# A change to a kernel

A Trainium2 kernel in Tile for eight cores. Each change is traced through the code before it is run; then its result is given, and at the end why.

## The inputs

From the reference program:

~~~python
D_MODEL = 1024
BATCH = 1
SEQ = 1024
DEPTH = 1
N_ATTN_HEADS = 8
ATTN_HEAD_DIM = 64
N_KV_GROUPS = 2
Q_LORA_RANK = 256
N_IDX_HEADS = 8
IDX_HEAD_DIM = 64
TOPK_MAX = 256
Q_BLOCK = 128
N_BUCKETS = 32
MAX_DISTANCE = 128
N_REC_HEADS = 4
REC_HEAD_DIM = 128
CHUNK = 64
FFN_HIDDEN = -(-8 * D_MODEL // (3 * 256)) * 256
ATTN_WIDTH = N_ATTN_HEADS * ATTN_HEAD_DIM
KV_WIDTH = N_KV_GROUPS * ATTN_HEAD_DIM
IDX_Q_WIDTH = N_IDX_HEADS * IDX_HEAD_DIM
REC_WIDTH = N_REC_HEADS * REC_HEAD_DIM
IN_SPLITS = [Q_LORA_RANK, KV_WIDTH, KV_WIDTH, IDX_HEAD_DIM, N_IDX_HEADS,
             REC_WIDTH, REC_WIDTH, REC_WIDTH, REC_WIDTH, 2 * D_MODEL]
IN_WIDTH = sum(IN_SPLITS)
IN_POINTS = [int(p) for p in np.cumsum(IN_SPLITS)[:-1]]
EPS = 1e-6
kernel_name = "hybrid_dsa_hgrn2_gated_block"
_drawn_inputs = setup_float32
def setup_float32(seed: int = 0) -> dict:
    key = jax.random.key(0)
    ks = jax.random.split(key, 20)
    f32 = jnp.float32
    def w(k, shape, fan_in):
        return jax.random.normal(k, shape, f32) * (fan_in ** -0.5)
    def gain(k, shape):
        return 1.0 + 0.02 * jax.random.normal(k, shape, f32)
    return {
        "x": jax.random.normal(ks[0], (BATCH, SEQ, D_MODEL), f32),
        "c": jax.random.normal(ks[1], (BATCH, D_MODEL), f32),
        "w_ada": w(ks[2], (DEPTH, D_MODEL, 6 * D_MODEL), D_MODEL),
        "b_ada": 0.02 * jax.random.normal(ks[3], (DEPTH, 6 * D_MODEL), f32),
        "norm1_w": gain(ks[4], (DEPTH, D_MODEL)),
        "w_in": w(ks[5], (DEPTH, D_MODEL, IN_WIDTH), D_MODEL),
        "q_norm_w": gain(ks[6], (DEPTH, Q_LORA_RANK)),
        "w_uq": w(ks[7], (DEPTH, Q_LORA_RANK, ATTN_WIDTH), Q_LORA_RANK),
        "w_uq_idx": w(ks[8], (DEPTH, Q_LORA_RANK, IDX_Q_WIDTH), Q_LORA_RANK),
        "rel_bias": 0.5 * jax.random.normal(ks[9], (N_BUCKETS, N_ATTN_HEADS), f32),
        "lb_logits": 0.5 * jax.random.normal(ks[10], (DEPTH + 1, REC_WIDTH), f32),
        "rec_norm_w": gain(ks[11], (DEPTH, REC_HEAD_DIM)),
        "w_branch_attn": w(ks[12], (DEPTH, ATTN_WIDTH, D_MODEL), ATTN_WIDTH),
        "w_branch_rec": w(ks[13], (DEPTH, REC_WIDTH, D_MODEL), REC_WIDTH),
        "w_out": w(ks[14], (DEPTH, D_MODEL, D_MODEL), D_MODEL),
        "norm2_w": gain(ks[15], (DEPTH, D_MODEL)),
        "w_ffn_gate": w(ks[16], (DEPTH, D_MODEL, FFN_HIDDEN), D_MODEL),
        "w_ffn_up": w(ks[17], (DEPTH, D_MODEL, FFN_HIDDEN), D_MODEL),
        "w_ffn_down": w(ks[18], (DEPTH, FFN_HIDDEN, D_MODEL), FFN_HIDDEN),
        "final_norm_w": gain(ks[19], (D_MODEL,)),
    }
def setup_float32(seed=0):
    import zlib
    import numpy as np
    out = dict(_drawn_inputs(seed))
    spreads = {}
    factors = {'norm1_w': 5.87,
     'q_norm_w': 8.0,
     'lb_logits': 5.801,
     'rec_norm_w': 8.0,
     'norm2_w': 15.811,
     'final_norm_w': 7.777,
     'rel_bias': 6.254}
    for name, (base, spread) in spreads.items():
        noise = np.random.default_rng([zlib.crc32(name.encode()), seed]).standard_normal(out[name].shape)
        drawn = base * np.exp(spread * noise) if base else spread * noise
        out[name] = __import__('jax').numpy.asarray(drawn.astype(out[name].dtype))
    for name, factor in factors.items():
        out[name] = (out[name] * factor).astype(out[name].dtype)
    return out
def setup_inputs():
    return {k: jnp.asarray(v).astype(jnp.bfloat16) for k, v in setup_float32(0).items()}
~~~

## The kernel

This version passes the check below. Parts that the changes do not touch are left out, as marked.

~~~python
import math
import numpy as np
import concourse.bass as bass
from concourse import mybir
from concourse.replica_groups import get_cc_xor_peer_info
BF = mybir.dt.bfloat16
F16 = mybir.dt.float16
F32 = mybir.dt.float32
U8 = mybir.dt.uint8
ALU = mybir.AluOpType
AF = mybir.ActivationFunctionType
AX = mybir.AxisListType
P = 128
NC = 8
D = 1024
EPS = 1e-6
NEG = -1e30
HID = 2816
NBIS = 9
BIG = 2.0 ** 100
GROUPS = [list(range(8))]
LN_SET = "natural_log_exp_and_others"
SILU_SET = "silu_and_others"
LEVELS = [64, 32, 16, 8, 4, 2, 1]
def input_shard_spec():
    return {"x": (None, ("core_a", "core_b", "hbm"), None)}
def t5_bucket_np(n):
    n = np.asarray(n, np.int64)
    nf = np.maximum(n, 1).astype(np.float32)
    large = 16 + (np.log(nf / np.float32(16)) / np.float32(math.log(8.0)) * np.float32(16)).astype(np.int32)
    large = np.minimum(large, 31)
    return np.where(n < 16, n, large)
# ... lines 33 to 77 left out
def kernel(tc, ins, outs):
    nc = tc.nc
    V, S, G, T, SP = nc.vector, nc.scalar, nc.gpsimd, nc.tensor, nc.sync
# ... lines 81 to 87 left out
    with ExitStack() as es:
        cp = es.enter_context(tc.sbuf_pool(name="cp", bufs=1))
# ... lines 90 to 93 left out
        ps = es.enter_context(tc.psum_pool(name="ps", bufs=1))
        dr = es.enter_context(tc.tile_pool(name="dr", bufs=1, space=bass.MemoryType.DRAM))
        bulk = []
        gate = None
        PACE = 3
        def ld(dst, src):
            i = SP.dma_start(dst, src)
            if len(bulk) >= PACE:
                tc.add_manual_dep(i.ins, bulk[-PACE].ins.name, mybir.DependencyInfo(mybir.DependencyClass.Sync, mybir.DependencyReason.DATA), reason="pace")
            if gate is not None:
                tc.add_manual_dep(i.ins, gate.ins.name, mybir.DependencyInfo(mybir.DependencyClass.Sync, mybir.DependencyReason.DATA), reason="gate")
            bulk.append(i)
        def after(i, j):
            tc.add_manual_dep(i.ins, j.ins.name, mybir.DependencyInfo(mybir.DependencyClass.NoSync, mybir.DependencyReason.DATA), reason="order")
        class Gated:
            def __init__(self, eng, ref):
                self.eng, self.ref = eng, ref
            def __getattr__(self, name):
                f = getattr(self.eng, name)
                def call(*a, **k):
                    i = f(*a, **k)
                    after(i, self.ref)
                    return i
                return call
        rows = cp.tile([P, P], BF, name="rows")
        V.memset(rows[:], 0.0)
        crow = cp.tile([8, P], BF, name="crow")
        eye = cp.tile([P, 2, P], F16, name="eye")
        S.dma_start(eye[:].rearrange("p a b -> p (a b)"), d_eye[:, :])
        S.dma_start(crow[:], ins["c"][0, :].rearrange("(k p) -> k p", p=P))
        S.preload_act_table_set(LN_SET)
        S.dma_start(rows[24:72, :], ins["b_ada"][0, :].rearrange("(k p) -> k p", p=P))
        G.dma_start(rows[8:16, :], ins["norm1_w"][0, :].rearrange("(k p) -> k p", p=P))
# ... lines 127 to 129 left out
        def wchunk(name):
            return wp.tile([P, 4096], BF, name=name, tag="w")
        pid_sp = SP.partition_id()
        pid_v = V.partition_id()
        pidt = cp.tile([P, 8], BF, name="pidt")
# ... lines 135 to 137 left out
        xs = cp.tile([P, D], BF, name="xs")
# ... lines 139 to 141 left out
        identb = cp.tile([P, P], BF, name="identb")
        V.tensor_copy(identb[:], ident)
        negb = cp.tile([P, P], BF, name="negb")
        V.tensor_scalar(negb[:], ident, NEG, None, op0=ALU.mult)
        win = ins["w_in"][0, :, :].rearrange("(k p) n -> p k n", p=P)
        wqkv = wchunk("wqkv")[:].rearrange("p (k n) -> p k n", k=8)
        wkx = cp.tile([P, 8, 72], BF, name="wkx")
        ld(wqkv[:, :, 256:512], win[:, :, 256:512])
        ld(wkx[:], win[:, :, 512:584])
        ld(wqkv[:, :, 0:256], win[:, :, 0:256])
        wuq = cp.tile([P, 2, 512], BF, name="wuq", tag="WU")
        wui = cp.tile([P, 2, 512], BF, name="wui", tag="WI")
        ld(wuq[:], ins["w_uq"][0, :, :].rearrange("(k p) n -> p k n", p=P))
        ld(wui[:], ins["w_uq_idx"][0, :, :].rearrange("(k p) n -> p k n", p=P))
        lbl = cp.tile([P, 2, 512], BF, name="lbl", tag="X2")
        ld(lbl[:], ins["lb_logits"][:, :].unsqueeze(0).to_broadcast([P, 2, 512]))
        pc = cp.tile([P, 96], F32, name="pc")
        ld(pc[:], d_pc[bass.ds(pid_sp, 1), :, :].rearrange("a p n -> (a p) n"))
        relb = cp.tile([32, 8], BF, name="relb")
        G.dma_start(relb, ins["rel_bias"][:, :])
        oh = cp.tile([32, 384], F16, name="oh")
        G.dma_start(oh[:], d_oh[:, :])
        def halves(v, src, kk):
            h = kk // 2
            ld(v[:, 0:h], src[:, 0:h])
            ld(v[:, h:kk], src[:, h:kk])
        def wcols(name, src, c0, n):
            v = wchunk(name)[:, 0:8 * n].rearrange("p (k n) -> p k n", k=8)
            halves(v, src[:, :, c0:c0 + n], 8)
            return v
        def wrows(name, src, r0, kk):
            v = wchunk(name)[:, 0:kk * 1024].rearrange("p (k n) -> p k n", k=kk)
            halves(v, src[r0:r0 + P * kk, :].rearrange("(k p) n -> p k n", p=P), kk)
            return v
        cols = cp.tile([P, 80], F32, name="cols")
        colc = ps.tile([P, 8], BF, name="colc", tag="fil")
        T.transpose(colc[:], crow[:], identb[0:8, 0:8])
        ccol = cp.tile([P, 8], F32, name="ccol")
        V.tensor_copy(ccol[:], colc[:])
        cs = cp.tile([P, 8], F32, name="cs")
        V.tensor_scalar(cs[:], ccol[:], -44.0, None, op0=ALU.max)
        S.activation(cs[:], cs[:], AF.Exp, scale=-1.0)
        S.activation(cs[:], cs[:], AF.Ln, bias=1.0)
        S.activation(cs[:], cs[:], AF.Exp, scale=-1.0)
        V.tensor_mul(cs[:], cs[:], ccol[:])
        cact = cp.tile([P, 8, 2], F16, name="cact")
        V.tensor_copy(cact[:, :, 0], cs[:])
        V.tensor_tensor(cact[:, :, 1], cs[:], cact[:, :, 0], op=ALU.subtract)
        def gather(every, mine, stream):
            with tc.collective(replica_groups=GROUPS, shared_outs=[every[:]], sems=1, stream=stream) as cc:
                (recv,) = cc.sems
                cc.remote_dma_broadcast_einops(every[:], mine[:], remote_sem=recv, repeat="R p f -> S p R f")
                cc.wait_inc(recv, 16, acquire=[every[:]])
        rot = cp.tile([P, 16, 3, P], F16, name="rot", tag="R")
        wkd = cp.tile([P, 8, 2, 64], BF, name="wkd")
        msk = cp.tile([P, D], F32, name="msk", tag="A")
        G.iota(msk[:], [[1, D]], base=0, channel_multiplier=0, allow_small_or_imprecise_dtypes=True)
        pmA = ps.tile([P, 2, 2], F32, name="pmA", tag="sm")
# ... lines 200 to 202 left out
        mmA = cp.tile([P, 2], F32, name="mmA")
        mmA_i = V.tensor_reduce(mmA[:], pmA[:], axis=AX.X, op=ALU.add)
        modA = cp.tile([P, 8, 2], F32, name="modA")
# ... lines 206 to 210 left out
        def gather_mod(both, ref):
            mine = cp.tile([P, 4], F32, name="mineB")
            after(G.tensor_tensor(mine[:], both[:, :, 0], both[:, :, 1], op=ALU.add), ref)
            every = cp.tile([P, 8, 4], F32, name="modB")
            gather(every, mine[:], "B")
            return every
        colp = ps.tile([P, P], BF, name="colp", tag="sm")
        T.transpose(colp[:], rows[:], identb[:])
        cols_i = V.tensor_copy(cols[:], colp[:, 0:80])
        def warm(n, pool, tag, ref):
            w = pool.tile([P, 512], F32, name="warm", tag=tag)
            for _ in range(n):
                after(T.matmul(w[:], lhsT=identb[:], rhs=xs[:, 0:512], start=True, stop=True), ref)
        warm(3, pb, "big", pmA_i)
        rlast, rfirst = [None], [None]
        def rstd_of(ssum, n, name, width=1):
            r = cp.tile([P, width], F32, name=name)
            rfirst[0] = V.tensor_scalar(r[:], ssum, 1.0 / n, EPS, op0=ALU.mult, op1=ALU.add)
            S.activation(r[:], r[:], AF.Ln)
            rlast[0] = S.activation(r[:], r[:], AF.Exp, scale=-0.5)
            return r
        junk = cp.tile([P, D], BF, name="junk")
        ss1 = cp.tile([P, 1], F32, name="ss1")
        S.activation(junk[:], xs[:], AF.Square, accum_out=ss1[:])
        r1 = rstd_of(ss1[:], D, "r1")
        dg1 = cp.tile([P, P], F16, name="dg1", tag="DG")
        after(cols_i, V.tensor_scalar(dg1[:], ident, r1[:], None, op0=ALU.mult))
        tlast = [None]
        def transT(name, src, dg):
            out = [None] * 8
            for g, (k0, k1) in enumerate(((5, 8), (0, 4), (4, 5))):
                t = (ps if g == 2 else pa).tile([P, k1 - k0, P], F32, name=f"{name}{g}", tag="fil" if g == 2 else "acc")
                for k in range(k0, k1):
                    tlast[0] = T.matmul(t[:, k - k0, :], lhsT=src[:, k * P:(k + 1) * P], rhs=dg, start=True, stop=True)
                    out[k] = t[:, k - k0, :]
            return out
        xnT = transT("xnT", xs, dg1[:])
        mA = cp.tile([P, 16], F32, name="mA")
# ... lines 249 to 251 left out
        a1 = cp.tile([P, 8], F32, name="a1")
        V.scalar_tensor_tensor(a1[:], mA[:, 8:16], 1.0, cols[:, 8:16], op0=ALU.add, op1=ALU.mult)
        KO = (5, 0, 6, 1, 7, 2, 3, 4)
        def modT(name, src, a, b):
            t0 = cp.tile([P, 5, P], F16, name=name + "a", tag="Ha")
            t1 = cp.tile([P, 3, P], F16, name=name + "b", tag="Hb")
            out = []
            for k in range(8):
                t = (t0 if k < 5 else t1)[:, k % 5, :]
                out.append(t)
            for k in KO:
                if k < 5:
                    vi = V.tensor_scalar(out[k], src[k], a[:, k:k + 1], b[:, k:k + 1], op0=ALU.mult, op1=ALU.add)
                else:
                    i = S.activation(out[k], src[k], AF.Identity, bias=b[:, k:k + 1], scale=a[:, k:k + 1])
            return out, i, vi
        hT, _, hT_i = modT("hT", xnT, a1, mA)
        def projT(out, w, c0, n, src=hT, nk=8):
            for k in KO:
                T.matmul(out, lhsT=w[:, k, c0:c0 + n], rhs=src[k], start=(k == KO[0]), stop=(k == KO[-1]))
        wuih = cp.tile([P, 2, 512], F16, name="wuih")
        wuqh = cp.tile([P, 2, 512], F16, name="wuqh")
        for w, wh in ((wui, wuih), (wuq, wuqh)):
            for k in range(2):
                i = V.tensor_scalar(wh[:, k, :], w[:, k, :], cols[:, 72 + k:73 + k], None, op0=ALU.mult)
                after(i, hT_i)
        kv_mine = cp.tile([P, 3, P], F16, name="kv_mine")
        kv_all = cp.tile([P, 8, 384], F16, name="kv_all", tag="U")
        warm(2, pb, "big", tlast[0])
        pk = pa.tile([P, 3, P], F32, name="pk", tag="acc")
# ... lines 282 to 286 left out
        gather(kv_all, kv_mine[:].rearrange("p a b -> p (a b)"), "kv")
        wrf = wcols("wrf", win, 1096, 512)
        ET = mybir.EngineType
        man = tc.manual_schedule(engines={ET.PE, ET.Activation, ET.DVE})
        man.__enter__()
        pq = pa.tile([P, 264], F32, name="pq", tag="acc")
# ... lines 293 to 297 left out
        pbv = ps.tile([8, 384], F32, name="pbv", tag="fil")
        T.matmul(pbv[:], lhsT=relb, rhs=oh[:], start=True, stop=True)
        cqn = cp.tile([P, 256], F16, name="cqn")
        V.tensor_copy(cqn[:], pq[:, 0:256])
        ssq = cp.tile([P, 1], F32, name="ssq")
        S.activation(junk[:, 0:256], pq[:, 0:256], AF.Square, accum_out=ssq[:])
        bv = cp.tile([8, 384], F16, name="bv")
        S.copy(bv[:], pbv[:])
        wi = cp.tile([P, 8], F32, name="wi")
        V.tensor_copy(wi[:], pq[:, 256:264])
        wab = cp.tile([P, 8], F32, name="wab")
        wmx = cp.tile([P, 1], F32, name="wmx")
        sgn = cp.tile([P, 8], F32, name="sgn")
        V.tensor_scalar(sgn[:], wi[:], 0.0, 2.0, op0=ALU.is_ge, op1=ALU.mult)
        V.tensor_scalar(sgn[:], sgn[:], -1.0, None, op0=ALU.add)
        cqT_p = pa.tile([P, 2, P], F16, name="cqT_p", tag="acc")
        for k in range(2):
            T.transpose(cqT_p[:, k, :], cqn[:, k * P:(k + 1) * P], ident)
        cqT = cp.tile([P, 2, P], F16, name="cqT")
        cqT_i = V.tensor_copy(cqT[:], cqT_p[:])
        rq_ = rstd_of(ssq[:], 256, "rq_")
        c44 = cp.tile([P, 1], F32, name="c44")
        G.memset(c44[:], 44.0)
        lbb = cp.tile([P, 2, 512], F32, name="lbb", tag="LB")
        lb, lb1 = lbb[:, 0, :], lbb[:, 1, :]
        after(G.tensor_tensor(lb1, lbl[:, 0, :], lbl[:, 1, :], op=ALU.subtract), kvm_i)
        def nat(w, name, tag, pool=ps):
            p = pool.tile([P, 512], F32, name=name, tag=tag)
            for k in range(8):
                T.matmul(p[:], lhsT=hT[k], rhs=w[:, k, :], start=(k == 0), stop=(k == 7))
            return p
        def sigm1(out, src):
            S.activation(out, src, AF.Relu, bias=c44[:])
        def sigm2(out):
            S.activation(out, out, AF.Exp, scale=-1.0, bias=c44[:])
            S.activation(out, out, AF.Ln, bias=1.0)
            S.activation(out, out, AF.Exp, scale=-1.0)
        def sigm_ops(out, src):
            return [lambda: sigm1(out, src),
                    lambda: S.activation(out, out, AF.Exp, scale=-1.0, bias=c44[:]),
                    lambda: S.activation(out, out, AF.Ln, bias=1.0),
                    lambda: S.activation(out, out, AF.Exp, scale=-1.0)]
        lbs = sigm_ops(lb, lb1)
        lbs[0]()
        lbs[1]()
        V.tensor_mul(wab[:], wi[:], sgn[:])
        dsg = cp.tile([P, 8, P], F16, name="dsg")
        def dsg_op(h):
            return (G if h % 2 else V).tensor_scalar(dsg[:, h, :], ident, sgn[:, h:h + 1], None, op0=ALU.mult)
        dsg_op(0)
        V.tensor_reduce(wmx[:], wab[:], axis=AX.X, op=ALU.max)
# ... lines 349 to 353 left out
        rq8 = cp.tile([P, 1], F32, name="rq8")
        V.tensor_scalar(rq8[:], rq_[:], 0.125, None, op0=ALU.mult)
        V.tensor_scalar(wab[:], wab[:], wmx[:], rq_[:], op0=ALU.mult, op1=ALU.mult)
        for h in (1, 3, 5, 7):
            dsg_i = dsg_op(h)
        warm(1, pb, "big", hT_i)
        pqi = pa.tile([P, 8, 64], F32, name="pqi", tag="acc")
        for k in range(2):
            T.matmul(pqi[:].rearrange("p a b -> p (a b)"), lhsT=cqT[:, k, :], rhs=wuih[:, k, :], start=(k == 0), stop=(k == 1))
        pqn = pb.tile([P, 512], F32, name="pqn", tag="big")
        for k in range(2):
            T.matmul(pqn[:], lhsT=cqT[:, k, :], rhs=wuqh[:, k, :], start=(k == 0), stop=(k == 1))
        prf = ps.tile([P, 512], F32, name="prf", tag="fil")
        for k in range(3):
            T.matmul(prf[:], lhsT=hT[k], rhs=wrf[:, k, :], start=(k == 0), stop=False)
        qis = cp.tile([P, 8, 64], F16, name="qis")
        V.tensor_tensor(qis[:], pqi[:], wab[:].unsqueeze(2).to_broadcast([P, 8, 64]), op=ALU.mult)
        qn = cp.tile([P, 4, 2, 64], F16, name="qn", tag="WH")
        S.activation(qn[:].rearrange("p b g d -> p g b d"), pqn[:].rearrange("p (g b d) -> p g b d", g=2, b=4), AF.Copy, scale=rq8[:])
        lbs[2]()
        lbs[3]()
        qiT_p = pa.tile([P, 4, P], F16, name="qiT_p", tag="acc")
# ... lines 376 to 378 left out
        qT_p = ps.tile([P, 4, P], F16, name="qT_p", tag="sm")
        for b in range(4):
            T.transpose(qT_p[:, b, :], qn[:, b].rearrange("p g d -> p (g d)"), ident)
        qT = cp.tile([P, 2, 4, P], F16, name="qT")
        after(G.memset(qT[64:128, 0], 0.0), dsg_i)
        after(G.memset(qT[0:64, 1], 0.0), dsg_i)
        qiT = cp.tile([P, 4, P], F16, name="qiT")
# ... lines 386 to 388 left out
        bvd = dr.tile([8, 384], F16, name="bvd")
        after(G.dma_start(bvd[:], bv[:]), dsg_i)
        nb = cp.tile([P, 8, 256], F16, name="nb")
# ... lines 392 to 397 left out
        cmat = cp.tile([P, 9, P], F16, name="cmat")
        ld(cmat[:].rearrange("p a b -> p (a b)"), d_cmat[:, :])
        wri = wcols("wri", win, 1608, 512)
        wrq = wcols("wrq", win, 584, 512)
        mlev = cp.tile([P, 8, 32], U8, name="mlev")
        ld(mlev[:].rearrange("p a b -> p (a b)"), d_mlev[:, :])
        wrg = wcols("wrg", win, 2120, 512)
        wgt = [wcols(f"wgt{i}", win, 2632 + 512 * i, 512) for i in range(3)]
        wadaBv = wchunk("wadaB")[:].rearrange("p (k n) -> p k n", k=8)
        halves(wadaBv, ins["w_ada"][0, :, bass.ds(pid_sp * 512 + 2048, 512)].rearrange("(k p) n -> p k n", p=P), 8)
        wbr_v = wrows("wbr", ins["w_branch_rec"][0], 0, 4)
        wba_v = wrows("wba", ins["w_branch_attn"][0], 0, 4)
        wout = [wrows(f"wout{i}", ins["w_out"][0], 512 * i, 4) for i in range(2)]
        wgt.append(wcols("wgt3", win, 2632 + 512 * 3, 512))
        fg = cp.tile([P, 512], F32, name="fg", tag="F2")
        Pm = cp.tile([P, 4, P], F16, name="Pm")
        Pc = cp.tile([P, 4, 32], F16, name="Pc")
        after(G.memset(Pm[:], 0.0), dsg_i)
        after(G.memset(Pc[:], 0.0), dsg_i)
        mk0 = Gated(G, dsg_i)
        mk0.tensor_scalar(msk[:], msk[:], -1e-7, None, op0=ALU.mult)
        mk3 = msk[:].rearrange("p (s k) -> p s k", s=8)
        mk0.tensor_tensor(mk3, mk3, pc[:, 88:96].unsqueeze(2).to_broadcast([P, 8, P]), op=ALU.add)
        mk0.affine_select(msk[:, 896:1024], msk[:, 896:1024], [[-1, P]], ALU.is_ge, -1e28, base=0, channel_multiplier=1)
        cnt = cp.tile([P, NBIS], F32, name="cnt")
        thr = cp.tile([P, 1], F32, name="thr")
        cmx = cp.tile([P, 1], F32, name="cmx")
        tj = cp.tile([P, 2], F32, name="tj")
        G.memset(cmx[:], 0.0)
        stp = cp.tile([P, NBIS + 1], F32, name="stp")
        G.tensor_copy(thr[:], pc[:, 0:1])
        for it in range(NBIS + 1):
            G.tensor_scalar(stp[:, it:it + 1], pc[:, 1:2], 0.5 ** (it + 1), None, op0=ALU.mult)
        sco = [pa.tile([P, 512], F32, name=f"sco{n}", tag="acc") for n in range(2)]
        def idx_mm(i):
            b, n = i // 2, i % 2
            lg = [pb.tile([P, 512], F32, name=f"lg{i}{u}", tag="big") for u in range(2)]
            for u in range(2):
                T.matmul(lg[u][:], lhsT=qiT[64 * u:64 * u + 64, b, :], rhs=rot[64 * u:64 * u + 64, 4 * n:4 * n + 4, 2, :], start=True, stop=True)
            return lg
        def qT_copy(u):
            S.copy(qT[64 * u:64 * u + 64, u], qT_p[64 * u:64 * u + 64])
# ... lines 440 to 442 left out
        for i in range(8):
            b, n = i // 2, i % 2
            r0 = wk.tile([P, 512], F16, name="r0", tag="r0")
            r1_ = wk.tile([P, 512], F16, name="r1_", tag="r1")
            S.activation(r0[:], lgs[i][0][:], AF.Relu)
            V.tensor_scalar(r1_[:], lgs[i][1][:], 0.0, None, op0=ALU.max)
            if i in fgs:
                fgs[i]()
            if i + 2 < 8:
                lgs.append(idx_mm(i + 2))
            for u, r in enumerate((r0, r1_)):
                sco_i = T.matmul(sco[n][:], lhsT=dsg[:, 2 * b + u, :], rhs=r[:], start=(i < 2 and u == 0), stop=(i >= 6 and u == 1))
        st = cp.tile([P, 16], F32, name="st")
        c18 = cp.tile([P, 1], F32, name="c18")
        nhalf = cp.tile([P, 4], F32, name="nhalf")
        G.memset(nhalf[:], -0.5)
        G.memset(c18[:], 1e-18)
        junk2 = cp.tile([P, D], BF, name="junk2")
        s32 = cp.tile([P, D], F32, name="s32", tag="B")
        h0, h1 = slice(0, 512), slice(512, 1024)
        S.activation(junk[:, h0], sco[0][:], AF.Identity, accum_out=st[:, 13:14])
        V.tensor_scalar(junk[:, h1], sco[1][:], 1.0, 0.0, op0=ALU.mult, op1=ALU.add, accum_out=st[:, 14:15])
        S.activation(junk2[:, h0], sco[0][:], AF.Square, scale=1.0 / 32.0, accum_out=st[:, 0:1])
        S.activation(junk2[:, h1], sco[1][:], AF.Square, scale=1.0 / 32.0, accum_out=st[:, 1:2])
        V.tensor_tensor(s32[:, h0], sco[0][:], msk[:, h0], op=ALU.add)
        mean = st[:, 2:3]
# ... lines 469 to 474 left out
        S.activation(st[:, 4:5], st[:, 3:4], AF.Ln, bias=c18[:])
        S.activation(st[:, 6:7], st[:, 4:5], AF.Exp, scale=-0.5)
        st_i = S.activation(st[:, 5:6], st[:, 4:5], AF.Exp, scale=0.5)
        s16 = cp.tile([P, D], BF, name="s16")
        V.tensor_scalar(s16[:], s32[:], mean, st[:, 6:7], op0=ALU.subtract, op1=ALU.mult)
        def first(i, e):
            after(i, sco_i if e is T else st_i)
            return i
        G.tensor_scalar(lb1, lb, -1.0, 1.0, op0=ALU.mult, op1=ALU.add)
        G.tensor_mul(fg[:], fg[:], lb1)
        G.tensor_add(fg[:], fg[:], lb)
        kk = cp.tile([P, 512], F16, name="kk")
        G.tensor_scalar(kk[:], fg[:], -1.0, 1.0, op0=ALU.mult, op1=ALU.add)
        g16 = cp.tile([P, 512], F16, name="g16")
        pri = nat(wri, "pri", "fil")
        vv = cp.tile([P, 512], F16, name="vv")
        S.copy(vv[:], pri[:])
        prq = ps.tile([P, 4, P], F32, name="prq", tag="sm")
# ... lines 493 to 495 left out
        sq = cp.tile([P, 512], F32, name="sq", tag="F1")
        rqc = cp.tile([P, 512], F32, name="rqc", tag="F3")
# ... lines 498 to 503 left out
        kT_p = ps.tile([P, 4, P], F16, name="kT_p", tag="fil")
        for h in range(4):
            T.transpose(kT_p[:, h, :], kk[:, h * P:(h + 1) * P], ident)
        kkT = cp.tile([P, 4, P], F16, name="kkT")
        S.copy(kkT[:], kT_p[:])
        eT = cp.tile([P, 4, 8, P], F16, name="eT", tag="E")
        qk = cp.tile([P, 7, 4, P], F16, name="qk", tag="Q")
        cm8 = cmat[:, 0:8, :].rearrange("p a b -> p (a b)")
        pes = {}
        def decay_mm(h):
            for n in range(2):
                pe_ = pa.tile([P, 512], F32, name=f"pe{h}{n}", tag="acc")
                T.matmul(pe_[:], lhsT=g16[:, h * P:(h + 1) * P], rhs=cm8[:, 512 * n:512 * n + 512], start=True, stop=True)
                pes[h, n] = pe_
        def decay_exp(h):
            for n in range(2):
                S.activation(eT[:, h, 4 * n:4 * n + 4].rearrange("p a b -> p (a b)"), pes[h, n][:], AF.Exp)
        pgs = {}
        def gate_mm(i, half, pool=pb, tag="big"):
            if half == 0:
                pgs[i] = pool.tile([P, 512], F32, name=f"pg{i}", tag=tag)
            for b in (2 * half, 2 * half + 1):
                projT(pgs[i][:, b * P:(b + 1) * P], wgt[i], b * P, P)
        sg = cp.tile([P, 512], F16, name="sg", tag="F3b")
        gat = cp.tile([P, 16, P], F16, name="gat")
        gatf = gat[:].rearrange("p a b -> p (a b)")
        def gate_copy(i):
            S.copy(gatf[:, 512 * i:512 * i + 512], pgs[i][:])
        u_mine = cp.tile([P, 520], F16, name="u_mine")
        u_all = cp.tile([P, 8, 520], F16, name="u_all", tag="U")
        qqT = cp.tile([P, 4, P], F16, name="qqT")
        decay_mm(0)
        pend = ps.tile([P, 512], F32, name="pend", tag="fil")
        T.matmul(pend[:], lhsT=cmat[:, 8, :], rhs=g16[:], start=True, stop=True)
        decay_exp(0)
        kend = cp.tile([P, 512], F16, name="kend", tag="KR")
        S.activation(kend[:], pend[:], AF.Exp)
        G.tensor_mul(kend[:], kend[:], kk[:])
        gate_mm(0, 0)
        ptot = ps.tile([P, 4], F32, name="ptot", tag="fil")
        for h in range(4):
# ... lines 545 to 547 left out
        ld4 = cp.tile([P, 4], F32, name="ld4")
# ... lines 549 to 553 left out
        pu = ps.tile([P, 4, P], F32, name="pu", tag="fil")
# ... lines 555 to 558 left out
        gather(u_all, u_mine[:], "u")
        gate_mm(0, 1)
        decay_mm(2)
        decay_exp(2)
        gate_mm(1, 0)
        decay_mm(3)
        decay_exp(3)
        S.copy(sg[:], prg[:])
        gate_copy(0)
        gate_mm(1, 1)
        gate_copy(1)
        gate_mm(2, 0)
        gate_mm(2, 1)
        gate_copy(2)
        jk_i = G.tensor_scalar(junk2[:], s16[:], -1e3, -BIG, op0=ALU.max, op1=ALU.mult)
        for l, n in enumerate(LEVELS):
# ... lines 575 to 580 left out
        qA = cp.tile([P, 4, P], F16, name="qA")
        def top(it, part):
            if part == 0:
                V.scalar_tensor_tensor(tj[:, 1:2], cnt[:, it:it + 1], 256.0, cnt[:, it:it + 1], op0=ALU.is_lt, op1=ALU.mult)
            else:
                V.tensor_tensor(cmx[:], cmx[:], tj[:, 1:2], op=ALU.max)
        for it in range(NBIS):
            V.tensor_scalar(junk[:], s16[:], thr[:], 0.0, op0=ALU.is_ge, op1=ALU.add, accum_out=cnt[:, it:it + 1])
            if it:
                top(it - 1, 0)
# ... lines 591 to 600 left out
        yv = cp.tile([P, D], F32, name="yv", tag="C")
# ... lines 602 to 605 left out
        m8 = cp.tile([P, 8], F32, name="m8")
        V.max(m8[:], yv[:])
        V.tensor_scalar(st[:, 11:12], rr, 8.5, lo, op0=ALU.is_ge, op1=ALU.mult)
        j8 = cp.tile([P, 8], F32, name="j8")
        V.scalar_tensor_tensor(j8[:], pc[:, 80:88], rr, m8[:], op0=ALU.is_equal, op1=ALU.mult, accum_out=st[:, 10:11])
        V.tensor_scalar(st[:, 12:13], st[:, 10:11], st[:, 11:12], -1e27, op0=ALU.add, op1=ALU.max)
        sel = cp.tile([P, D], BF, name="sel")
        V.tensor_scalar(sel[:], s32[:], st[:, 12:13], NEG, op0=ALU.is_lt, op1=ALU.mult)
        oat = pa.tile([P, 8, 64], F32, name="oat", tag="acc")
        lsum = cp.tile([P, 8], F32, name="lsum")
        nmax = cp.tile([P, 8], F32, name="nmax")
        nm0 = cp.tile([P, 8], F32, name="nm0")
        scs, mss, prs, pTs, pTps = [], [], [], [], []
        def hd(i):
            return i // 2 + 4 * (i % 2)
        def att_mm(i):
            b, u = i // 2, i % 2
            sc = [pb.tile([P, 512], F32, name=f"sc{i}{n}", tag="big") for n in range(2)]
            for n in range(2):
                T.matmul(sc[n][:], lhsT=qT[:, u, b, :], rhs=rot[:, 4 * n:4 * n + 4, 0, :], start=True, stop=(n == 0))
            T.matmul(sc[1][:, 256:512], lhsT=anti, rhs=nb[:, hd(i), :], start=False, stop=True)
            scs.append(sc)
        def att_ms(i, between=None):
            h = hd(i)
            ms = cp.tile([P, D], F32, name="ms", tag="C" if i % 2 == 0 else "B")
            for n in range(2):
                hs = slice(512 * n, 512 * n + 512)
                V.tensor_tensor_reduce(ms[:, hs], scs[i][n][:], sel[:, hs], scale=-1.0, scalar=nm0[:, h:h + 1] if n else 3e38, op0=ALU.add, op1=ALU.min, accum_out=(nmax if n else nm0)[:, h:h + 1])
                if n == 0 and between is not None:
                    between()
            mss.append(ms)
        def att_exp(i):
            h = hd(i)
            pr = wk.tile([P, D], F16, name="pr", tag="pr")
            S.activation(pr[:], mss[i][:], AF.Exp, bias=nmax[:, h:h + 1], scale=-1.0, accum_out=lsum[:, h:h + 1])
            prs.append(pr)
        def att_tr(i):
            pT_p = (ps if i % 2 else pa).tile([P, 8, P], F16, name="pT_p", tag="sm" if i % 2 else "acc")
            for j in range(8):
                T.transpose(pT_p[:, j, :], prs[i][:, j * P:(j + 1) * P], ident)
            pTps.append(pT_p)
            pTs.append(wk.tile([P, 8, P], F16, name="pT", tag="pT"))
        def att_pv(i):
            for j in range(8):
                T.matmul(oat[:, hd(i), :], lhsT=pTs[i][:, j, :], rhs=rot[:, j, 1, 64 * (i % 2):64 * (i % 2) + 64], start=(j == 0), stop=(j == 7))
        ONV = (1, 5, 6)
        wj = cp.tile([P, 4, 7], F32, name="wj")
        def state_weights():
            ldm = cp.tile([P, 8, 4], F32, name="ldm")
            G.tensor_tensor(ldm[:], u_all[:, :, 512:516], u_all[:, :, 516:520], op=ALU.add)
            G.tensor_tensor(ldm[:], ldm[:], pc[:, 8:16].unsqueeze(2).to_broadcast([P, 8, 4]), op=ALU.mult)
            for j in range(6, 0, -1):
                G.tensor_tensor(ldm[:, j], ldm[:, j], ldm[:, j + 1], op=ALU.add)
            wj_i = G.tensor_tensor(wj[:, :, 0:7], ldm[:, 1:8].rearrange("p j h -> p h j"), pc[:, 72:79].unsqueeze(1).to_broadcast([P, 4, 7]), op=ALU.add)
            return wj_i
        def state_scale():
            S.activation(wj[:].rearrange("p a b -> p (a b)"), wj[:].rearrange("p a b -> p (a b)"), AF.Exp)
            for j in range(7):
                uj = u_all[:, j, 0:512].rearrange("p (h d) -> p h d", h=4)
                us_i = G.tensor_tensor(uj, uj, wj[:, :, j:j + 1].to_broadcast([P, 4, P]), op=ALU.mult)
            return us_i
        lev = []
        def wide_mm(h0):
            if not lev:
                lev.append(ps.tile([P, 4, P], F32, name="pA", tag="fil"))
            for h in (h0, h0 + 1):
                for l, s0, n in ((0, 0, 64), (1, 0, 32), (1, 64, 32)):
                    T.matmul(lev[0][s0:s0 + n, h, s0 + n:s0 + 2 * n], lhsT=qk[:, l, h, s0:s0 + n], rhs=qk[:, l, h, s0 + n:s0 + 2 * n], start=True, stop=True)
        def wide_copy(k):
            s0, n = ((0, 64), (0, 32), (64, 32))[k]
            V.tensor_copy(Pm[s0:s0 + n, :, s0 + n:s0 + 2 * n], lev[0][s0:s0 + n, :, s0 + n:s0 + 2 * n])
        def near_mm(l0, l1):
            pC = ps.tile([P, 4, 4, 32], F32, name="pC", tag="fil")
            for l in range(l0, l1):
                for h in range(4):
                    for j in range(4):
                        js = slice(32 * j, 32 * j + 32)
                        a, b = (qk[:, l, h, js], qk[:, l, h, js]) if l < 7 else (kkT[:, h, js], qqT[:, h, js])
                        T.matmul(pC[js, l - l0, h, :], lhsT=a, rhs=b, start=True, stop=True, tile_position=(0, 32 * j))
            lev.append(pC)
        def near_copy(l0, l1):
            for l in range(l0, l1):
                V.copy_predicated(Pc[:], mlev[:, l, :].unsqueeze(1).to_broadcast([P, 4, 32]), lev[-1][:, l - l0])
        def near_place():
            for j in range(4):
                js = slice(32 * j, 32 * j + 32)
                V.tensor_copy(Pm[js, :, js], Pc[js])
        pm_t = []
        mmB = cp.tile([P, 4, 2], F32, name="mmB")
        mB = cp.tile([P, 32], F32, name="mB")
        a2 = cp.tile([P, 8], F32, name="a2")
        mg = cp.tile([P, 2, 8], F16, name="mg")
        po_t = []
        def pmB_mm():
            pm = ps.tile([P, 4, 2], F32, name="pmB", tag="fil")
            pm_t.append(pm)
            for b in range(4):
                for k in range(8):
                    T.matmul(pm[:, b, :], lhsT=wadaBv[:, k, b * P:(b + 1) * P], rhs=cact[:, k, :], start=(k == 0), stop=(k == 7))
        def modB_chain():
            after(G.tensor_tensor(mB[:], modB[:].rearrange("p a b -> p (a b)"), cols[:, 40:72], op=ALU.add), us_i)
            G.tensor_scalar(mg[:, 0, :], mB[:, 0:8], 0.5, None, op0=ALU.mult)
            G.tensor_copy(mg[:, 1, :], mB[:, 24:32])
            G.tensor_scalar(a2[:], mB[:, 16:24], 1.0, None, op0=ALU.add)
            G.tensor_tensor(a2[:], a2[:], cols[:, 16:24], op=ALU.mult)
        gbp = []
        def gb_mm(q):
            g = pb.tile([P, 512], F32, name=f"gbp{q}", tag="big")
            for k in range(4):
                r = 4 * q + k
                T.matmul(g[:, k * P:(k + 1) * P], lhsT=ident[0:16, r:r + 1].to_broadcast([16, P]), rhs=mgT[:], start=True, stop=True)
            gbp.append(g)
        def po_mm(h):
            if not po_t:
                po_t.append(ps.tile([P, 4, P], F32, name="po", tag="fil"))
            po = po_t[0]
            for j in range(7):
                T.matmul(po[:, h, :], lhsT=qA[:, h, :], rhs=u_all[:, j, h * P:(h + 1) * P], start=(j == 0), stop=False)
            T.matmul(po[:, h, :], lhsT=Pm[:, h, :], rhs=vv[:, h * P:(h + 1) * P], start=False, stop=True)
        att_mm(0)
        for i in range(10):
            cv = i - 2 if i - 2 in ONV else None
            def vcopy(c=cv, i=i):
                if c is not None:
                    V.tensor_copy(pTs[c][:], pTps[c][:])
                if i == 2:
                    for k in range(3):
                        wide_copy(k)
                if i == 4:
                    near_copy(2, 6)
                if i == 5:
                    near_copy(6, 8)
                if i == 6:
                    near_place()
# ... lines 740 to 744 left out
                vcopy()
            if 1 <= i < 9:
                att_exp(i - 1)
            if i >= 2 and cv is None:
                S.copy(pTs[i - 2][:], pTps[i - 2][:])
            if i >= 3:
                att_pv(i - 3)
            if i == 0:
                wj_i = state_weights()
                qA_i = G.tensor_tensor(qA[:], eT[:, :, 7, :], qqT[:], op=ALU.mult)
                after(qA_i, wj_i)
            if i == 2:
                us_i = state_scale()
            if i == 3:
                S.copy(mmB[:], pm_t[0][:])
                modB = gather_mod(mmB, wj_i)
                modB_chain()
            if 1 <= i < 9:
                att_tr(i - 1)
            if i == 7:
                po_mm(0)
                po_mm(1)
            if i == 9:
                po_mm(2)
                po_mm(3)
            if i < 2:
                wide_mm(2 * i)
            if i == 2:
                pmB_mm()
            if i == 3:
                near_mm(2, 6)
            if i == 4:
                near_mm(6, 8)
        V.tensor_copy(pTs[7][:, 0:4], pTps[7][:, 0:4])
        S.copy(pTs[7][:, 4:8], pTps[7][:, 4:8])
        S.preload_act_table_set(SILU_SET)
        S.activation(gatf[:, 0:1024], gatf[:, 0:1024], AF.Tanh, scale=0.5)
        att_pv(7)
        gate_mm(3, 0, ps, "sm")
        linv = cp.tile([P, 8], F32, name="linv")
        V.reciprocal(linv[:], lsum[:])
        sso = cp.tile([P, 4], F32, name="sso")
        on = cp.tile([P, 8, 64], F16, name="on", tag="ON")
        V.tensor_tensor(on[:], oat[:], linv[:].unsqueeze(2).to_broadcast([P, 8, 64]), op=ALU.mult)
        po = po_t[0]
        S.activation(sg[:], sg[:], AF.Silu)
        for h in range(4):
            S.activation(junk[:, 0:128], po[:, h, :], AF.Square, accum_out=sso[:, h:h + 1])
        oT_p = pa.tile([P, 4, P], F16, name="oT_p", tag="acc")
        on_f = on[:].rearrange("p a b -> p (a b)")
        for k in range(4):
            T.transpose(oT_p[:, k, :], on_f[:, k * P:(k + 1) * P], ident)
        oT = cp.tile([P, 4, P], F16, name="oT")
        V.tensor_copy(oT[:], oT_p[:])
        ro = cp.tile([P, 4], F32, name="ro")
        G.tensor_scalar(ro[:], sso[:], 1.0 / 128, EPS, op0=ALU.mult, op1=ALU.add)
        G.tensor_tensor(ro[:], ro[:], nhalf[:], op=ALU.pow)
        recn = cp.tile([P, 4, P], F16, name="recn", tag="F2")
        V.tensor_tensor(recn[:], po[:], ro[:].unsqueeze(2).to_broadcast([P, 4, P]), op=ALU.mult)
        rec = cp.tile([P, 512], F16, name="rec", tag="KR")
        V.tensor_mul(rec[:], recn[:].rearrange("p a b -> p (a b)"), sg[:])
        wg_s = ins["w_ffn_gate"][0, :, :].rearrange("(k p) n -> p k n", p=P)
        wu_s = ins["w_ffn_up"][0, :, :].rearrange("(k p) n -> p k n", p=P)
        wgu = []
        SPARE = {4: "Q", 5: "U", 6: "R"}
        for i in range(11):
            c = cp.tile([P, 4096], BF, name=f"wgu{i}", tag=SPARE[i]) if i in SPARE else wchunk(f"wgu{i}")
            v = c[:].rearrange("p (a k n) -> p a k n", a=2, k=8)
            ld(v[:, 0], wg_s[:, :, 256 * i:256 * i + 256])
            ld(v[:, 1], wu_s[:, :, 256 * i:256 * i + 256])
            wgu.append(v)
        fnw = cp.tile([P, D], BF, name="fnw", tag="X")
        wdn = []
        for i in range(6):
            kk = min(4, 22 - 4 * i)
            v = wrows(f"wdn{i}", ins["w_ffn_down"][0], 512 * i, kk)
            wdn += [v[:, k] for k in range(kk)]
        ld(fnw[:], ins["final_norm_w"][:].unsqueeze(0).to_broadcast([P, D]))
        def branch_mm(w, src, n, name):
            py = pb.tile([P, 512], F32, name=f"py{name}{n}", tag="big")
            for b in range(4):
                for k in range(4):
                    T.matmul(py[:, b * P:(b + 1) * P], lhsT=w[:, k, (4 * n + b) * P:(4 * n + b + 1) * P], rhs=src[:, k, :], start=(k == 0), stop=(k == 3))
            return py
        def branch_gate(py, first, n, name):
            o = cp.tile([P, 512], F16, name=f"{name}{n}", tag=f"{name}{n}")
            c0 = 128 * first + 512 * n
            V.scalar_tensor_tensor(o[:], gatf[:, c0:c0 + 512], 1.0, py[:], op0=ALU.add, op1=ALU.mult)
            return o
        pa0 = branch_mm(wba_v, oT, 0, "ma")
        pa1 = branch_mm(wba_v, oT, 1, "ma")
        gate_mm(3, 1)
        S.activation(gatf[:, 1024:1536], gatf[:, 1024:1536], AF.Tanh, scale=0.5)
        S.activation(gatf[:, 1536:2048], pgs[3][:], AF.Tanh, scale=0.5)
        S.preload_act_table_set(LN_SET)
        matt = [branch_gate(pa0, 0, 0, "ma"), branch_gate(pa1, 0, 1, "ma")]
        rT_p = ps.tile([P, 4, P], F16, name="rT_p", tag="fil")
        for k in range(4):
            T.transpose(rT_p[:, k, :], rec[:, k * P:(k + 1) * P], ident)
        recT = cp.tile([P, 4, P], F16, name="recT", tag="ON")
        V.tensor_scalar(recT[:], rT_p[:], cols[:, 74:75], None, op0=ALU.mult)
        pr0 = branch_mm(wbr_v, recT, 0, "mr")
        pr1 = branch_mm(wbr_v, recT, 1, "mr")
        mgT_p = ps.tile([16, P], F16, name="mgT_p", tag="fil")
        T.transpose(mgT_p[:], mg[:].rearrange("p a b -> p (a b)"), ident)
        mgT = cp.tile([16, P], F16, name="mgT")
# ... lines 851 to 853 left out
        gbt = cp.tile([P, 2, D], F16, name="gbt")
        gb = [gbt[:, 0, :], gbt[:, 1, :]]
        def gb_copy(q):
            S.copy(gb[q // 2][:, 512 * (q % 2):512 * (q % 2) + 512], gbp[q][:])
# ... lines 858 to 861 left out
        for n, py in enumerate((pr0, pr1)):
            mrec.append(branch_gate(py, 8, n, "mr"))
            V.tensor_tensor(matt[n][:], matt[n][:], mrec[n][:], op=ALU.add)
            mixT += [matt[n][:, k * P:(k + 1) * P] for k in range(4)]
        x2 = cp.tile([P, D], F32, name="x2", tag="LB")
        pw = [pa.tile([P, 512], F32, name=f"pw{n}", tag="acc") for n in range(2)]
        pw2 = ps.tile([P, 256], F32, name="pw2", tag="sm")
        WS = [(pw[0][:], 0, 512), (pw[1][:, 0:256], 512, 768), (pw2[:], 768, 1024)]
# ... lines 870 to 877 left out
        ss2 = cp.tile([P, 3], F32, name="ss2")
        x2h = cp.tile([P, D], F16, name="x2h", tag="X2")
        for n, (out, c0, c1) in enumerate(WS):
            hs = slice(c0, c1)
            V.tensor_tensor(x2[:, hs], out, gb[0][:, hs], op=ALU.mult)
            V.tensor_tensor(x2[:, hs], x2[:, hs], xs[:, hs], op=ALU.add)
            sq2_i = S.activation(junk[:, hs], x2[:, hs], AF.Square, accum_out=ss2[:, n:n + 1])
            if n < 2:
                G.tensor_copy(x2h[:, hs], x2[:, hs])
            else:
                V.tensor_copy(x2h[:, hs], x2[:, hs])
        V.tensor_scalar(ss2[:, 0:1], ss2[:, 0:1], ss2[:, 1:2], ss2[:, 2:3], op0=ALU.add, op1=ALU.add)
        r2 = rstd_of(ss2[:, 0:1], D, "r2")
        dg2 = cp.tile([P, P], F16, name="dg2", tag="DG")
        V.tensor_scalar(dg2[:], ident, r2[:], None, op0=ALU.mult)
        x2T = transT("x2T", x2h, dg2[:])
        h2T, last, _ = modT("h2T", x2T, a2, mB[:, 8:16])
        after(S.preload_act_table_set(SILU_SET), last)
        man.__exit__(None, None, None)
        pf = [pa.tile([P, 512], F32, name=f"pf{n}", tag="acc") for n in range(2)]
        hid = cp.tile([P, 22, P], BF, name="hid", tag="E")
        for i in range(11):
            ph = [pb.tile([P, 512], F32, name=f"ph{a}", tag="big") for a in range(2)]
# ... lines 901 to 903 left out
            sgt = wk.tile([P, 2, P], F32, name="sgt", tag="r0")
            last = S.activation(sgt[:], ph[0][:, 0:256].rearrange("p (a b) -> p a b", a=2), AF.Silu)
            V.tensor_tensor(hid[:, 2 * i:2 * i + 2, :], sgt[:], ph[1][:, 0:256].rearrange("p (a b) -> p a b", a=2), op=ALU.mult)
        after(S.preload_act_table_set(LN_SET), last)
        pq4 = pb.tile([P, 512], F32, name="pq4", tag="big")
        DS = [(pf[0][:, 0:512], 0, 512), (pf[1][:, 0:256], 512, 768), (pq4[:, 0:256], 768, 1024)]
        def down(n, k0, k1):
            out, c0, c1 = DS[n]
            for k in range(k0, k1):
                T.matmul(out, lhsT=hid[:, k, :], rhs=wdn[k][:, c0:c1], start=(k == 0), stop=(k == 21))
# ... lines 914 to 918 left out
        x3 = cp.tile([P, D], F32, name="x3", tag="B")
        ss3 = cp.tile([P, 3], F32, name="ss3")
        y = cp.tile([P, D], BF, name="y", tag="WU")
        for n in range(3):
# ... lines 923 to 925 left out
            V.tensor_tensor(x3[:, hs], x3[:, hs], x2[:, hs], op=ALU.add)
            S.activation(junk[:, hs], x3[:, hs], AF.Square, accum_out=ss3[:, n:n + 1])
        xf = cp.tile([P, 512], F32, name="xf", tag="C")
        V.tensor_tensor(xf[:, 0:256], x3[:, 512:768], fnw[:, 512:768], op=ALU.mult)
        G.tensor_tensor(xf[:, 256:512], x3[:, 768:1024], fnw[:, 768:1024], op=ALU.mult)
        V.tensor_scalar(ss3[:, 0:1], ss3[:, 0:1], ss3[:, 1:2], ss3[:, 2:3], op0=ALU.add, op1=ALU.add)
        r3 = rstd_of(ss3[:, 0:1], D, "r3")
        for q in range(2):
            V.scalar_tensor_tensor(y[:, 256 * q:256 * q + 256], x3[:, 256 * q:256 * q + 256], r3[:], fnw[:, 256 * q:256 * q + 256], op0=ALU.mult, op1=ALU.mult)
            S.activation(y[:, 512 + 256 * q:768 + 256 * q], xf[:, 256 * q:256 * q + 256], AF.Copy, scale=r3[:])
        ya = [wp.tile([P, 8, 512], BF, name=f"y_all{n}", tag="w") for n in range(2)]
        o = outs[0][0, :, :].rearrange("(r p) d -> p r d", r=8)
        NQ = 4
        HS = [slice(256 * n, 256 * n + 256) for n in range(NQ)]
        YS = [ya[n // 2][:, :, 256 * (n % 2):256 * (n % 2) + 256] for n in range(NQ)]
# ... lines 941 to 943 left out
                def route(r):
                    return get_cc_xor_peer_info(arm.logical - rank + r, r, node_id_4=arm.node_id_4)
# ... lines 946 to 968 left out
~~~

## The check

Each version is built for the chip and then run in the instruction-level simulator with its race detector on. The run must end, and the outputs must be finite and agree with the reference within bounds. A version can fail by a data race, a semaphore race, a deadlock, NaN or inf, wrong values, a read of memory that it has not written, or a refusal by the build. The simulator fills memory that was never written with NaN and refuses most reads of bytes that still belong to an earlier tile. Tile gives a tile its slot at its first write; tiles of one tag take their slots in the order in which the code first writes them, while other ready work may be reordered; a deadlock over slots is found when the kernel is built.

## Change 1, to the kernel above

~~~diff
--- before.py
+++ after.py
@@ -402,13 +402,12 @@
         mlev = cp.tile([P, 8, 32], U8, name="mlev")
         ld(mlev[:].rearrange("p a b -> p (a b)"), d_mlev[:, :])
         wrg = wcols("wrg", win, 2120, 512)
-        wgt = [wcols(f"wgt{i}", win, 2632 + 512 * i, 512) for i in range(3)]
+        wgt = [wcols(f"wgt{i}", win, 2632 + 512 * i, 512) for i in range(4)]
         wadaBv = wchunk("wadaB")[:].rearrange("p (k n) -> p k n", k=8)
         halves(wadaBv, ins["w_ada"][0, :, bass.ds(pid_sp * 512 + 2048, 512)].rearrange("(k p) n -> p k n", p=P), 8)
         wbr_v = wrows("wbr", ins["w_branch_rec"][0], 0, 4)
         wba_v = wrows("wba", ins["w_branch_attn"][0], 0, 4)
         wout = [wrows(f"wout{i}", ins["w_out"][0], 512 * i, 4) for i in range(2)]
-        wgt.append(wcols("wgt3", win, 2632 + 512 * 3, 512))
         fg = cp.tile([P, 512], F32, name="fg", tag="F2")
         Pm = cp.tile([P, 4, P], F16, name="Pm")
         Pc = cp.tile([P, 4, 32], F16, name="Pc")
@@ -454,8 +453,6 @@
                 sco_i = T.matmul(sco[n][:], lhsT=dsg[:, 2 * b + u, :], rhs=r[:], start=(i < 2 and u == 0), stop=(i >= 6 and u == 1))
         st = cp.tile([P, 16], F32, name="st")
         c18 = cp.tile([P, 1], F32, name="c18")
-        nhalf = cp.tile([P, 4], F32, name="nhalf")
-        G.memset(nhalf[:], -0.5)
         G.memset(c18[:], 1e-18)
         junk2 = cp.tile([P, D], BF, name="junk2")
         s32 = cp.tile([P, D], F32, name="s32", tag="B")
@@ -715,6 +712,9 @@
                 r = 4 * q + k
                 T.matmul(g[:, k * P:(k + 1) * P], lhsT=ident[0:16, r:r + 1].to_broadcast([16, P]), rhs=mgT[:], start=True, stop=True)
             gbp.append(g)
+        sso = cp.tile([P, 4], F32, name="sso")
+        def sso_op(h):
+            V.tensor_tensor_reduce(junk[:, 0:128], po_t[0][:, h, :], po_t[0][:, h, :], scale=1.0, scalar=0.0, op0=ALU.mult, op1=ALU.add, accum_out=sso[:, h:h + 1])
         def po_mm(h):
             if not po_t:
                 po_t.append(ps.tile([P, 4, P], F32, name="po", tag="fil"))
@@ -723,6 +723,9 @@
                 T.matmul(po[:, h, :], lhsT=qA[:, h, :], rhs=u_all[:, j, h * P:(h + 1) * P], start=(j == 0), stop=False)
             T.matmul(po[:, h, :], lhsT=Pm[:, h, :], rhs=vv[:, h * P:(h + 1) * P], start=False, stop=True)
         att_mm(0)
+        gate_mm(3, 0, ps, "sm")
+        gate_mm(3, 1)
+        gate_copy(3)
         for i in range(10):
             cv = i - 2 if i - 2 in ONV else None
             def vcopy(c=cv, i=i):
@@ -745,7 +748,7 @@
                 vcopy()
             if 1 <= i < 9:
                 att_exp(i - 1)
-            if i >= 2 and cv is None:
+            if 2 <= i < 9 and cv is None:
                 S.copy(pTs[i - 2][:], pTps[i - 2][:])
             if i >= 3:
                 att_pv(i - 3)
@@ -753,20 +756,24 @@
                 wj_i = state_weights()
                 qA_i = G.tensor_tensor(qA[:], eT[:, :, 7, :], qqT[:], op=ALU.mult)
                 after(qA_i, wj_i)
-            if i == 2:
+            if i == 3:
                 us_i = state_scale()
-            if i == 3:
                 S.copy(mmB[:], pm_t[0][:])
                 modB = gather_mod(mmB, wj_i)
                 modB_chain()
             if 1 <= i < 9:
                 att_tr(i - 1)
-            if i == 7:
+            if i == 6:
                 po_mm(0)
                 po_mm(1)
-            if i == 9:
+            if i == 7:
                 po_mm(2)
                 po_mm(3)
+                sso_op(0)
+                sso_op(1)
+            if i == 8:
+                sso_op(2)
+                sso_op(3)
             if i < 2:
                 wide_mm(2 * i)
             if i == 2:
@@ -776,31 +783,26 @@
             if i == 4:
                 near_mm(6, 8)
         V.tensor_copy(pTs[7][:, 0:4], pTps[7][:, 0:4])
+        ro = rstd_of(sso[:], 128, "ro", 4)
         S.copy(pTs[7][:, 4:8], pTps[7][:, 4:8])
         S.preload_act_table_set(SILU_SET)
+        S.activation(sg[:], sg[:], AF.Silu)
         S.activation(gatf[:, 0:1024], gatf[:, 0:1024], AF.Tanh, scale=0.5)
+        S.activation(gatf[:, 1024:2048], gatf[:, 1024:2048], AF.Tanh, scale=0.5)
+        S.preload_act_table_set(LN_SET)
         att_pv(7)
-        gate_mm(3, 0, ps, "sm")
         linv = cp.tile([P, 8], F32, name="linv")
         V.reciprocal(linv[:], lsum[:])
-        sso = cp.tile([P, 4], F32, name="sso")
+        recn = cp.tile([P, 4, P], F16, name="recn", tag="F2")
+        V.tensor_tensor(recn[:], po_t[0][:], ro[:].unsqueeze(2).to_broadcast([P, 4, P]), op=ALU.mult)
         on = cp.tile([P, 8, 64], F16, name="on", tag="ON")
         V.tensor_tensor(on[:], oat[:], linv[:].unsqueeze(2).to_broadcast([P, 8, 64]), op=ALU.mult)
-        po = po_t[0]
-        S.activation(sg[:], sg[:], AF.Silu)
-        for h in range(4):
-            S.activation(junk[:, 0:128], po[:, h, :], AF.Square, accum_out=sso[:, h:h + 1])
         oT_p = pa.tile([P, 4, P], F16, name="oT_p", tag="acc")
         on_f = on[:].rearrange("p a b -> p (a b)")
         for k in range(4):
             T.transpose(oT_p[:, k, :], on_f[:, k * P:(k + 1) * P], ident)
         oT = cp.tile([P, 4, P], F16, name="oT")
         V.tensor_copy(oT[:], oT_p[:])
-        ro = cp.tile([P, 4], F32, name="ro")
-        G.tensor_scalar(ro[:], sso[:], 1.0 / 128, EPS, op0=ALU.mult, op1=ALU.add)
-        G.tensor_tensor(ro[:], ro[:], nhalf[:], op=ALU.pow)
-        recn = cp.tile([P, 4, P], F16, name="recn", tag="F2")
-        V.tensor_tensor(recn[:], po[:], ro[:].unsqueeze(2).to_broadcast([P, 4, P]), op=ALU.mult)
         rec = cp.tile([P, 512], F16, name="rec", tag="KR")
         V.tensor_mul(rec[:], recn[:].rearrange("p a b -> p (a b)"), sg[:])
         wg_s = ins["w_ffn_gate"][0, :, :].rearrange("(k p) n -> p k n", p=P)
@@ -832,17 +834,13 @@
             V.scalar_tensor_tensor(o[:], gatf[:, c0:c0 + 512], 1.0, py[:], op0=ALU.add, op1=ALU.mult)
             return o
         pa0 = branch_mm(wba_v, oT, 0, "ma")
-        pa1 = branch_mm(wba_v, oT, 1, "ma")
-        gate_mm(3, 1)
-        S.activation(gatf[:, 1024:1536], gatf[:, 1024:1536], AF.Tanh, scale=0.5)
-        S.activation(gatf[:, 1536:2048], pgs[3][:], AF.Tanh, scale=0.5)
-        S.preload_act_table_set(LN_SET)
-        matt = [branch_gate(pa0, 0, 0, "ma"), branch_gate(pa1, 0, 1, "ma")]
         rT_p = ps.tile([P, 4, P], F16, name="rT_p", tag="fil")
         for k in range(4):
             T.transpose(rT_p[:, k, :], rec[:, k * P:(k + 1) * P], ident)
         recT = cp.tile([P, 4, P], F16, name="recT", tag="ON")
         V.tensor_scalar(recT[:], rT_p[:], cols[:, 74:75], None, op0=ALU.mult)
+        pa1 = branch_mm(wba_v, oT, 1, "ma")
+        matt = [branch_gate(pa0, 0, 0, "ma"), branch_gate(pa1, 0, 1, "ma")]
         pr0 = branch_mm(wbr_v, recT, 0, "mr")
         pr1 = branch_mm(wbr_v, recT, 1, "mr")
         mgT_p = ps.tile([16, P], F16, name="mgT_p", tag="fil")
~~~

### Trace

1. The diff, in order.
 - `wgt` loads four chunks in one comprehension. wgt3 moves ahead of wadaB, wbr, wba and wout in tag "w" of `wp`.
 - `nhalf` and its memset go.
 - `sso` is declared earlier. The new `sso_op(h)` is a Vector `tensor_tensor_reduce` on `po_t[0]` (ps, tag "fil"), with output `junk[:, 0:128]` and accumulator `sso[:, h:h+1]`.
 - `gate_mm(3, 0, ps, "sm")`, `gate_mm(3, 1)` and `gate_copy(3)` come right after `att_mm(0)`.
 - The Scalar copy of `pTs` is limited to `2 <= i < 9`.
 - `state_scale` moves from i=2 to i=3. `po_mm` moves from i=7/9 to i=6/7. `sso_op` runs at i=7/8.
 - `ro` comes from `rstd_of`, the gpsimd pow chain goes, and Silu, the later Tanh work, the `LN_SET` preload and `recn` move up.
 - The `rT_p`/`recT` block precedes `pa1`, and the late gate work goes.

2. Weight slots. Does the new "w" order make a cycle? The buffer count of `wp` is in left-out lines. The chunks first written before wgt3 include wrf, wri, wrq, wrg and wgt0 to wgt2. `pri = nat(wri...)` and the three gate products stand before `att_mm(0)`, and `S.copy(sg[:], prg[:])` shows that the wrg product precedes `att_mm(0)` too. The printed lines give no cycle.

3. Early gate 3. Its bank is the "sm" slot, one buffer in `ps`. The next "sm" tile is `pT_p` for head index 1, written by `att_tr(1)` at i=2. `gate_copy(3)` reads `pgs[3]` before the loop, so the slot is free by then. The destination is `gatf[:, 1536:2048]` of 16*128 = 2048 columns, so the index is in range. Half 0 writes columns 0 to 255, half 1 columns 256 to 511, and the copy reads all 512. The later `S.activation(gatf[:, 1024:2048], ...)` needs gate 2 (1024 to 1535) and gate 3, both copied before. This closes on `gate_copy(3)`.

4. Copies of `pTs`. At i=2, cv=0 is not in ONV=(1, 5, 6), because `i - 2` = 0, so Scalar copies index 0. At i=3 `vcopy` on Vector takes index 1. At i=8 index 6 goes to Vector. At i=9 index 7 is no longer copied in the loop. Who fills it before `att_pv(7)`? `V.tensor_copy(pTs[7][:, 0:4], ...)` and `S.copy(pTs[7][:, 4:8], ...)` cover all eight blocks, and both stand before `att_pv(7)`. In the loop i=9 runs `att_pv(6)`, whose copy was issued at i=8. No byte goes unwritten.

5. State path. At i=3 `us_i = state_scale()` runs before `modB_chain()`, which names `us_i`, so the name is bound. `pm_t[0]` comes from `pmB_mm()` at i=2. The Exp on `wj` waits for `wj_i`, issued at i=0. `S.copy(mmB...)` follows it on Scalar, and the exchange of `mineB` follows that. Nothing earlier waits on `modB`. The order is consistent.

6. Early `po_mm`. The "fil" sequence is pA (i=0), pmB (end of i=2), pC (i=3), pC (i=4), po (i=6). The second pC is read by `near_copy(6, 8)` in `vcopy` at i=5, so the bank comes free. `near_place()` writes the diagonal blocks of `Pm` in `vcopy` at i=6. The call lies partly in left-out lines 740 to 744, but the visible `vcopy()` tail precedes the `if i == 6` block. `po_mm(0)` thus reads a `Pm` whose writes were traced earlier. `u_all` was scaled by the gpsimd products traced at i=3. `qA` was issued at i=0. There is no premature read.

7. Bank sharing of po. At i=7 `po_mm(2)`, `po_mm(3)` on TensorE and then `sso_op(0)`, `sso_op(1)` on Vector touch one bank. Could they collide? They are traced in that order on one tile, and Tile orders two engines on the same bank within a tensor. `sso_op(2)` and `sso_op(3)` follow at i=8. Each head's first matmul has `start=True`, which clears the bits of the bank, but each head finishes its chain before the next starts, so no partial sum is open. Neither a race nor a lost accumulation appears.

8. Operands of `sso_op`. The line is
 `V.tensor_tensor_reduce(junk[:, 0:128], po_t[0][:, h, :], po_t[0][:, h, :], scale=1.0, scalar=0.0, op0=ALU.mult, op1=ALU.add, accum_out=sso[:, h:h + 1])`.
 Are both tensor inputs legal? `po` is created with `ps.tile(...)` and `ps` is `tc.psum_pool`, so input 0 and input 1 are both tensors in PSUM. The Trainium skill (PSUM page) states that a VectorE instruction may take at most one tensor input from PSUM. Given two, the chip reads the second as zeros and reports no error. Only pointer scalars and the match-value pairs are exempt, and this instruction is neither. The two inputs name the same bytes, but the exception list does not include that.
 The other uses in the kernel differ: `att_ms` pairs `scs[i][n]` in PSUM with `sel` in SBUF, and `recn` pairs po with `ro` in SBUF. The removed code squared po with `S.activation(..., AF.Square)`, which has one tensor input. The new instruction therefore breaks an operand rule, and it is issued four times.

9. What follows if it were let through with the chip's behaviour: x*0 summed over 128 columns gives `sso` = 0. `rstd_of(sso[:], 128, "ro", 4)` gives (0/128 + 1e-6)^-0.5 = 1000 instead of the inverse root mean square. `recn` would be finite and far off in scale, and `rec` would carry that into the merge. That route ends in wrong values, later than a refusal at build.

10. The tail. `rstd_of` takes `sso` of width 4 and makes r of `[P, 4]`, which fits. Ln and Exp run before `S.preload_act_table_set(SILU_SET)`, so the log/exp set is active. Silu and both Tanh calls sit between the two preloads. `recn` reads po before `rT_p` needs "fil", and its Vector issue precedes. `recT` (tag "ON") follows the transposes of `on` on TensorE. `pa1` and `matt` keep their "big" slots as before, and every wait points backwards. The visible uses of `nhalf` are all removed.

11. Weighing. Scheduling, slots and names close on the printed lines. The one fault is step 8: a Vector instruction with two PSUM tensor inputs, certain on any schedule. A check of the builder would meet it first, before any value exists. If no such check exists, the wrong norm of step 9 is next, and a simulator that reads both inputs faithfully would let it pass. The expected outcome is a refusal by the build over `sso_op`.

Verdict before the run: the build refuses it (chance of passing: 15 in 100).

### Result

The version was refused by the build.

~~~text
AssertionError: custom_op TENSOR_TENSOR_REDUCE: in0 and in1 are both PSUM; copy one to SBUF first
~~~

## Trying a fix

Step 8 found this: in0 and in1 of TENSOR_TENSOR_REDUCE in `sso_op` are both `po_t[0]`, hence PSUM. A repair must square with at most one PSUM tensor input; the Scalar Square needs neither a copy nor scratch and keeps the early calls. No other printed line pairs two PSUM inputs.

~~~diff
--- before.py
+++ after.py
@@ -715,5 +715,5 @@
         sso = cp.tile([P, 4], F32, name="sso")
         def sso_op(h):
-            V.tensor_tensor_reduce(junk[:, 0:128], po_t[0][:, h, :], po_t[0][:, h, :], scale=1.0, scalar=0.0, op0=ALU.mult, op1=ALU.add, accum_out=sso[:, h:h + 1])
+            S.activation(junk[:, 0:128], po_t[0][:, h, :], AF.Square, accum_out=sso[:, h:h + 1])
         def po_mm(h):
             if not po_t:
~~~

The patched instruction takes one PSUM tensor and its four sums still finish before `rstd_of`. Scalar uses Square and Exp under LN_SET already, and every `sso_op` follows its `po_mm`, so no backward wait appears. No tile is added. The remaining risk is a second fault hidden by the refusal, chiefly in the new weight order of tag "w" or in left-out lines 740 to 744. That risk looks small. Chance of passing: 85 in 100.

The patched version passed the check.

The run confirms that one PSUM input per square is enough for the build, and that the early calls pass in the simulator; the patched version was not run on a chip. The Square does write its elementwise result to scratch, `junk[:, 0:128]`; what it does not need is a new scratch tile. The patch cures the fault and adds no order by hand. It gives up one part of the change: the four squares return from Vector to Scalar, whose queue also holds the loop's `att_exp`. The early `po_mm` and `rstd_of` stay.

## Why change 1 failed

The deciding rule is in the message, and the Trainium skill's page on PSUM states the same limit: a VectorE instruction may take at most one tensor input from PSUM. That both inputs name the same bytes does not exempt them. What protected these sums before the change was their form: `S.activation(junk[:, 0:128], po[:, h, :], AF.Square, accum_out=...)` squares its only tensor input.

On a chip. The build refuses this version, so no program exists and nothing reaches a chip.

The trace in hindsight. Step 8 decided it, and its count of four issues holds: two at i=7 and two at i=8. Step 11's doubt whether a builder check exists is settled by the assertion.

Two details misread the code and a third goes beyond it, without harm to the verdict. Step 4 writes `cv=0` at i=2, where the code sets `cv` to `None` because 0 is not in `ONV`; Scalar does copy index 0. Step 10 gives `matt` a "big" slot, but `branch_gate` makes it in `cp` under the tags "ma0" and "ma1"; only the products `pa0` and `pa1` lie in "big". Step 9's word "finite" is not shown, since `recn` is F16 and no printed line bounds `po`.

Step 2 rested on left-out lines for the buffer count of `wp`, and step 6 on partly left-out lines around `vcopy()`. The refusal comes while the instruction is built, so it settles none of the scheduling doubts in steps 2 to 7. The patched version keeps that reordering, with the squares on Scalar, and passes the check, which supports those closings in the simulator. Step 7's pairing of TensorE with Vector on the bank of `po` becomes TensorE with Scalar for the squares.

To carry over. When a Vector instruction takes two tensor inputs, as when a sum of squares moves from a one-input Scalar `activation` to a Vector `tensor_tensor_reduce`, check in which memory each of them lies, even when both are the same slice. At most one may be in PSUM; pointer scalars and the inputs of the match-value pairs do not count.
